# A change to a kernel

A Trainium2 kernel in Tile. Each change is traced through the code before it is run; then its result is given, and at the end why.

## The inputs

From the reference program:

~~~python
D_MODEL = 1024
BATCH = 1
SEQ = 1024
DEPTH = 2
CTX_LEN = 256
GRID_W = 64
N_MIXERS = 3
ROPE_BASE = 10000.0
EPS = 1e-6
BLOCK = 128
A_HEADS = 16
A_KV_HEADS = 4
A_GROUP = A_HEADS // A_KV_HEADS
A_HEAD_DIM = D_MODEL // A_HEADS
A_WIDTH = A_HEADS * A_HEAD_DIM
A_KV_WIDTH = A_KV_HEADS * A_HEAD_DIM
A_IN = 2 * A_WIDTH + 2 * A_KV_WIDTH
WINDOW = 128
B_HEADS = 16
B_NOPE = 64
B_ROPE = 32
B_V = 64
B_Q_LORA = D_MODEL // 2
B_KV_LORA = D_MODEL // 4
B_WIDTH = B_HEADS * B_V
B_IN = B_Q_LORA + B_KV_LORA + B_ROPE + B_WIDTH
C_INNER = 2 * D_MODEL
C_HEAD_DIM = 64
C_HEADS = C_INNER // C_HEAD_DIM
C_GROUPS = 4
C_HPG = C_HEADS // C_GROUPS
C_STATE = 128
C_CONV_K = 3
C_CHUNK = 128
C_CONV_DIM = C_INNER + 2 * C_GROUPS * C_STATE
C_IN = C_INNER + C_CONV_DIM + 2 * C_HEADS
DT_MIN = 1e-3
DT_MAX = 1e-1
kernel_name = "hybrid_interleaved_swa_mla_ssd_prefix_ctx"
F32 = jnp.float32
_drawn_inputs = setup_inputs
def setup_inputs(seed: int = 0) -> dict:
    key = jax.random.key(seed)
    ks = iter(jax.random.split(key, 40))
    def nrm(shape, scale):
        return jax.random.normal(next(ks), shape, jnp.float32) * scale
    def gain(shape):
        return 1.0 + nrm(shape, 0.05)
    D = D_MODEL
    n_a, n_b, n_c = (len(range(k, DEPTH, N_MIXERS)) for k in range(N_MIXERS))
    dt_cols = jnp.where(jnp.arange(C_IN) >= C_INNER + C_CONV_DIM, 0.1, 1.0).astype(jnp.float32)
    dt0 = jnp.exp(jax.random.uniform(next(ks), (n_c, 2, C_HEADS), jnp.float32, math.log(DT_MIN), math.log(DT_MAX)))
    a_init = jax.random.uniform(next(ks), (n_c, 2, C_HEADS), jnp.float32, 1.0, 16.0)
    return {
        "x": nrm((BATCH, SEQ, D), 1.0),
        "c": nrm((BATCH, D), 1.0),
        "ctx": nrm((BATCH, CTX_LEN, D), 1.0),
        "c_ctx": nrm((D,), 1.0),
        "ada_w": nrm((DEPTH, D, 3 * D), 0.5 * D ** -0.5),
        "ada_b": nrm((DEPTH, 3 * D), 0.02),
        "norm_g": gain((DEPTH, D)),
        "final_g": gain((D,)),
        "a_w_in": nrm((n_a, D, A_IN), D ** -0.5),
        "a_sink": nrm((n_a, A_HEADS), 1.0),
        "a_w_out": nrm((n_a, A_WIDTH, D), A_WIDTH ** -0.5),
        "b_w_in": nrm((n_b, D, B_IN), D ** -0.5),
        "b_q_norm": gain((n_b, B_Q_LORA)),
        "b_w_uq": nrm((n_b, B_Q_LORA, B_HEADS * (B_NOPE + B_ROPE)), B_Q_LORA ** -0.5),
        "b_kv_norm": gain((n_b, B_KV_LORA)),
        "b_w_ukv": nrm((n_b, B_KV_LORA, B_HEADS * (B_NOPE + B_V)), B_KV_LORA ** -0.5),
        "b_w_out": nrm((n_b, B_WIDTH, D), B_WIDTH ** -0.5),
        "c_w_in": nrm((n_c, D, C_IN), D ** -0.5) * dt_cols,
        "c_conv_w": nrm((n_c, C_CONV_K, C_CONV_DIM), C_CONV_K ** -0.5),
        "c_conv_b": nrm((n_c, C_CONV_DIM), 0.02),
        "c_dt_bias": dt0 + jnp.log(-jnp.expm1(-dt0)),
        "c_a_log": jnp.log(a_init),
        "c_d": 1.0 + nrm((n_c, C_HEADS), 0.1),
        "c_norm": gain((n_c, C_INNER)),
        "c_w_out": nrm((n_c, C_INNER, D), C_INNER ** -0.5),
    }
def setup_inputs(seed=0):
    import zlib
    import numpy as np
    out = dict(_drawn_inputs(seed))
    spreads = {}
    factors = {'ctx': 4.702,
     'ada_b': 8.0,
     'norm_g': 8.0,
     'a_sink': 8.0,
     'b_q_norm': 8.0,
     'b_w_uq': 4.357,
     'b_kv_norm': 8.0}
    for name, (base, spread) in spreads.items():
        noise = np.random.default_rng([zlib.crc32(name.encode()), seed]).standard_normal(out[name].shape)
        drawn = base * np.exp(spread * noise) if base else spread * noise
        out[name] = __import__('jax').numpy.asarray(drawn.astype(out[name].dtype))
    for name, factor in factors.items():
        out[name] = (out[name] * factor).astype(out[name].dtype)
    return out
~~~

## The kernel

This version passes the check below. Parts that the changes do not touch are left out, as marked.

~~~python
from contextlib import ExitStack
import numpy as np
import concourse.bass as bass
import concourse.tile as tile
from concourse import mybir
from concourse._compat import with_exitstack
F32 = mybir.dt.float32
F32R = mybir.dt.float32r
BF16 = mybir.dt.bfloat16
AF = mybir.ActivationFunctionType
ALU = mybir.AluOpType
AX = mybir.AxisListType
PSUM = bass.MemoryType.PSUM
DRAM = bass.MemoryType.DRAM
D = 1024
SEQ = 1024
CTX = 256
TOK = SEQ + CTX
NT = TOK // 128
NP = TOK // 256
EPS = 1e-6
KB = 256
R_KB = 152
F_KB = 52
NEG = -1e30
A_SCALE = 64 ** -0.5
B_SCALE = 96 ** -0.5
class Ring:
    def __init__(self, arena, offs_kb, words):
        self.bufs = [arena[:, int(o * KB) : int(o * KB) + words] for o in offs_kb]
        self.i = 0
    def next(self):
        b = self.bufs[self.i % len(self.bufs)]
        self.i += 1
        return b
def shp(ap, *dims):
    n = 1
    for d in dims:
        n *= d
    ap = ap[:, 0:n]
    if len(dims) == 1:
        return ap
    names = "abcdefg"[: len(dims)]
    kw = {c: d for c, d in zip(names[1:], dims[1:])}
    return ap.rearrange("p (" + " ".join(names) + ") -> p " + " ".join(names), **kw)
@with_exitstack
def kernel_body(ctx: ExitStack, tc: tile.TileContext, t, out, dbg=None):
    nc = tc.nc
    dbg = dbg or {}
    cpool = ctx.enter_context(tc.tile_pool(name="cpool", bufs=1))
    dpool = ctx.enter_context(tc.tile_pool(name="dpool", bufs=1, space=DRAM))
    ppool = ctx.enter_context(tc.tile_pool(name="ppool", bufs=1, space=PSUM))
    PB = ppool.tile([128, 8, 512], F32, name="PB")
    R = cpool.tile([128, R_KB * KB], F32R, name="arena_r")
    F = cpool.tile([128, F_KB * KB], F32, name="arena_f")
    ident = cpool.tile([128, 128], F32, name="ident")
    small = cpool.tile([128, 512], F32, name="small")
    krF = cpool.tile([128, NT, 32], F32, name="krF")
    q0_d = dpool.tile([TOK, D], F32, name="q0_d")
    g0_d = dpool.tile([8, 128, TOK], F32, name="g0_d")
    x1_d = dpool.tile([TOK, D], F32, name="x1_d")
    q1_d = dpool.tile([SEQ, 16 * 96], F32, name="q1_d")
    g1_d = dpool.tile([8, 128, SEQ], F32, name="g1_d")
    og_d = dpool.tile([8, 128, SEQ], F32, name="og_d")
    gate_d = dpool.tile([2, 2, D], F32, name="gate_d")
    load = nc.sync.dma_start
    load2 = nc.scalar.dma_start
    def r_at(kb, *dims):
        n = int(np.prod(dims))
        return shp(R[:, int(kb * KB) : int(kb * KB) + n], *dims)
    def f_at(kb, *dims):
        n = int(np.prod(dims))
        return shp(F[:, int(kb * KB) : int(kb * KB) + n], *dims)
    _so = [0]
    def sm(n):
        o = _so[0]
        _so[0] += n
        assert _so[0] <= 512
        return small[:, o : o + n]
    class Banks:
        def __init__(self, *banks):
            self.banks = banks
            self.i = 0
        def __call__(self):
            b = self.banks[self.i % len(self.banks)]
            self.i += 1
            if isinstance(b, int):
                return PB[:, b, :]
            return PB[:, b[0] : b[0] + 2, :].rearrange("p a b -> p (a b)")
    pss = Banks(0, 1, 2, 3, 4, 5)
    pst = Banks(6, 7)
    def split(hi, lo, src, lo_eng=None):
        nc.scalar.copy(hi, src)
        (lo_eng or nc.vector).tensor_sub(lo, src, hi.bitcast(F32))
    def mm3(o, a, b, first, last):
        (ah, al), (bh, bl) = a, b
        nc.tensor.matmul(o, ah, bh, start=first, stop=False)
        nc.tensor.matmul(o, al, bh, start=False, stop=False)
        nc.tensor.matmul(o, ah, bl, start=False, stop=last)
    cc = sm(16)
    load(out=cc, in_=t["cc"])
    sc = sm(16)
    nc.vector.memset(sc, 0.0)
    nc.scalar.activation(sc, sc, AF.Silu)
    nc.scalar.activation(sc, cc, AF.Silu)
    sc = shp(sc, 8, 2)
    sel = shp(sm(4), 2, 2)
    nc.vector.memset(sel, 0.0)
    for i in range(2):
        nc.vector.memset(sel[:, i, i : i + 1], 1.0)
    mhalf = sm(1)
    nc.vector.memset(mhalf, -0.5)
    adab = shp(sm(48), 2, 24)
    ng = shp(sm(16), 2, 8)
    sink8 = sm(16)
    def load_small():
        load2(out=ident, in_=t["ident"])
        load2(out=adab, in_=t["adab_col"].rearrange("p (l j) -> p l j", l=2))
        load2(out=ng, in_=t["norm_g_col"].rearrange("p (l j) -> p l j", l=2))
        load2(out=sink8, in_=t["a_sink"].partition_broadcast(128))
        nc.vector.tensor_scalar_mul(sink8, sink8, 1.0 / A_SCALE)
    class AdaLN:
        def __init__(self, layer):
            self.layer = layer
            self.A = shp(sm(16), 8, 2)
            self.B = shp(sm(16), 8, 2)
        def product(self, cb, stage, res):
            ps = pss()
            for k in range(0, 8, 2):
                w = shp(stage.next(), 2, 512)
                src = t["ada_w"][self.layer, k * 128 : k * 128 + 256, cb * 512 : cb * 512 + 512]
                src = src.rearrange("(k p) n -> p k n", p=128)
                if k == 0 and cb == 2:
                    for i in range(2):
                        load(out=w[:, i, :], in_=src[:, i, :])
                else:
                    load(out=w, in_=src)
# ... lines 138 to 140 left out
            yield
        def product_vec(self, cb, stage, acc, res):
            nw = 1 if self.layer == 1 and cb >= 4 else 2
            accs = [acc.next() for _ in range(nw)]
# ... lines 145 to 156 left out
            res.append(ps)
        def half(self, what, prod, tmp):
            l = self.layer
            rows = []
# ... lines 161 to 178 left out
        def gate(self, cb, prod, tmp):
            l = self.layer
            res = []
            yield from prod(cb, res)
            ps = res[0]
            m = tmp.next()
            load2(out=m[0:2], in_=t["ada_b"][l, cb * 512 : cb * 512 + 512].partition_broadcast(2))
            nc.vector.tensor_add(m[0:2], ps[0:2], m[0:2])
            load2(out=gate_d[l, :, (cb - 4) * 512 : (cb - 4) * 512 + 512], in_=m[0:2])
    def build_x(p, src, xr, xtr, junk):
        xt = shp(xtr.next(), 8, 256)
        for j in range(2):
# ... lines 191 to 197 left out
            for q in range(2):
                ps = shp(pst(), 4, 128)
                for c in range(4):
                    nc.tensor.transpose(ps[:, c, :], x[:, (4 * q + c) * 128 : (4 * q + c + 1) * 128], ident)
                nc.scalar.copy(xt[:, 4 * q : 4 * q + 4, j * 128 : j * 128 + 128], ps)
        return xt
    def build_h(p, xt, hT, A, B, fast=False):
        w = 1 if p == 0 else 0
        for k in range(8):
            nc.vector.tensor_scalar(xt[:, k, :], xt[:, k, :], A[:, k, w : w + 1], B[:, k, w : w + 1], ALU.mult, ALU.add)
            if k % 2:
                hi = hT[:, 0, k - 1 : k + 1, :]
                nc.scalar.copy(hi, xt[:, k - 1 : k + 1, :])
                eng = nc.vector if fast or k % 4 == 1 else nc.gpsimd
                eng.tensor_sub(hT[:, 1, k - 1 : k + 1, :], xt[:, k - 1 : k + 1, :], hi.bitcast(F32))
    class SmallRing:
        def __init__(self, n, w):
            self.t = shp(sm(n * w), n, w)
            self.n = n
            self.i = 0
        def __call__(self):
            b = self.t[:, self.i % self.n, :]
            self.i += 1
            return b
    sm_ring = SmallRing(24, 4)
    sm_ring8 = SmallRing(6, 8)
    sm_ring12 = SmallRing(6, 12)
    def load_w(dst, src, stage, nk, n, lo_eng=None, col0=0):
        per = max(1, 512 // n)
        for k in range(0, nk, per):
            st = shp(stage.next(), per, n)
            load(out=st, in_=src[k * 128 : (k + per) * 128, col0 : col0 + n].rearrange("(k p) n -> p k n", p=128))
            split(dst[:, 0, k : k + per, :], dst[:, 1, k : k + per, :], st, lo_eng or nc.gpsimd)
    def rope(o, u, cos, sin, nh, dim, tmp):
        hf = dim // 4
        nc.vector.tensor_mul(o, u, cos.unsqueeze(1).to_broadcast([128, nh, dim]))
        uv = u.rearrange("p h (a b c) -> p h a b c", a=2, b=2)
        sv = sin.rearrange("p (a b c) -> p a b c", a=2, b=2)
        tv = tmp.rearrange("p h (a b c) -> p h a b c", a=2, b=2)
        for b in range(2):
            nc.vector.tensor_mul(
                tv[:, :, :, b, :],
                uv[:, :, :, 1 - b, :],
                sv[:, :, b, :].unsqueeze(1).to_broadcast([128, nh, 2, hf]),
            )
        nc.gpsimd.tensor_add(o, o, tmp)
    hT = [r_at(16 * p, 2, 8, 256) for p in range(NP)]
    wst = [80, 96]
    kT = r_at(112, 4, TOK)
    V = r_at(132, NT, 4, 128)
    cosa = f_at(0, 8, 64)
# ... lines 249 to 257 left out
    def src0(i):
        if i < 2:
            return t["ctx"][i * 128 : i * 128 + 128, :]
        return t["x"][(i - 2) * 128 : (i - 1) * 128, :]
    w_in = t["a_w_in"]
    blocks = [1280, 1024, 0, 256, 512, 768, 1536, 1792, 2048, 2304]
    wt = {}
    def fetch(bi, eng=None):
        wt[bi] = r_at(wst[bi % 2], 2, 8, 256)
        load_w(wt[bi], w_in, stg, 8, 256, lo_eng=eng, col0=blocks[bi])
# ... lines 268 to 273 left out
    for _ in s1:
        pass
    fetch(0, nc.vector)
    for _ in ada0.half(0, prod0, mtmp):
# ... lines 278 to 281 left out
    def ada_vec():
        stage = Ring(F, [14, 16, 18, 20], 512)
        acc = Ring(F, [22, 24, 26, 28], 512)
        tmp = Ring(F, [30, 32], 512)
        for cb in (4, 5):
            yield from ada0.gate(cb, lambda c, res: ada0.product_vec(c, stage, acc, res), tmp)
        vec = lambda c, res: ada1.product_vec(c, stage, acc, res)
        for what in (1, 0):
            yield from ada1.half(what, vec, tmp)
        for cb in (4, 5):
            yield from ada1.gate(cb, vec, tmp)
    ada_steps = ada_vec()
    def proj_a(bi, p):
        c0 = blocks[bi]
        W = wt[bi]
# ... lines 297 to 337 left out
        def rest():
            for ti, kk in kks:
                pt = shp(pst(), 4, 128)
                for hh in range(4):
                    nc.tensor.transpose(pt[:, hh, :], kk[:, hh].rearrange("p b c -> p (b c)"), ident)
                nc.scalar.copy(kT[:, :, ti * 128 : ti * 128 + 128], pt)
# ... lines 344 to 350 left out
    rbr = Ring(F, [42, 47], 256)
    or1, or2, rtr = (Ring(F, [o], 256) for o in (43, 44, 45))
    Pr = Ring(F, [14 + 2.5 * i for i in range(8)], 640)
# ... lines 354 to 358 left out
    qtr = Ring(R, [80, 84], 1024)
# ... lines 360 to 363 left out
    psv = Banks(5)
    def load_wo(Wo, src, ring, engs):
        i = 0
        for k in range(8):
            for c in range(2):
                st = ring.next()
                load(out=st, in_=src[k * 128 : k * 128 + 128, c * 512 : c * 512 + 512])
                cs = slice(c * 512, c * 512 + 512)
                split(Wo[k][:, 0, cs], Wo[k][:, 1, cs], st, engs[i % len(engs)])
                i += 1
    class UnitA:
        def __init__(self, ti, g):
            self.ti, self.g = ti, g
            self.isx = ti >= 2
            self.k0, self.k1 = max(2, ti - 1), min(NT - 1, ti + 1)
            self.nloc = (self.k1 - self.k0 + 1) if self.isx else 0
            self.chunks = (list(range(self.k0, self.k1 + 1)) if self.isx else []) + [0, 1]
            self.m = len(self.chunks)
            self.nk = self.m * 128
            self.Ps = []
            self.PT = {}
        def prep(self):
            ti, g = self.ti, self.g
            qd = shp(qr.next(), 4, 2, 64)
            for b in range(2):
                load(
                    out=qd[:, :, b, :],
                    in_=q0_d[ti * 128 : ti * 128 + 128, g * 256 : g * 256 + 256].rearrange("p (h d) -> p h d", h=4),
                )
            self.gt = shp(gr.next(), 2, 128)
            load(out=self.gt, in_=g0_d[2 * g : 2 * g + 2, :, ti * 128 : ti * 128 + 128].rearrange("c p n -> p c n"))
            pq = shp(pst3(), 4, 128)
            for h in range(4):
                nc.tensor.transpose(pq[:, h, :], qd[:, h].rearrange("p b c -> p (b c)"), ident)
            self.qT = shp(qtr.next(), 2, 4, 128)
            split(self.qT[:, 0], self.qT[:, 1], pq)
            self.mx, self.nm, self.den, self.esk = sm_ring(), sm_ring(), sm_ring(), sm_ring()
        def score(self, h):
            g, qT = self.g, self.qT
            P = Pr.next()
            self.Ps.append(P)
            sk = sink8[:, 4 * g + h : 4 * g + h + 1]
            nl = self.nloc * 128
            parts = [(nl, 256, 0, 0)]
            if nl:
                parts.append((0, nl, self.k0 * 128, (self.k0 - (self.ti - 1)) * 128))
            mx = None
            for i, (po, n, ko, mo) in enumerate(parts):
                S = pss3()[:, 0:n]
                nc.tensor.matmul(S, qT[:, 0, h, :], kT[:, g, ko : ko + n], start=True, stop=False)
                nc.tensor.matmul(S, qT[:, 1, h, :], kT[:, g, ko : ko + n], start=False, stop=True)
                prev = sk if mx is None else mx
                mx = (self.mx if i == 0 else self.esk)[:, h : h + 1]
                o, mk = P[:, po : po + n], mask[:, mo : mo + n]
                if i == 0:
                    mk = zeros
                nc.vector.tensor_tensor_reduce(o, S, mk, 1.0, prev, ALU.add, ALU.max, mx)
            nm = self.nm[:, h : h + 1]
            nc.vector.tensor_scalar_mul(nm, mx, -A_SCALE)
            nc.scalar.activation(
                P[:, 0 : self.nk], P[:, 0 : self.nk], AF.Exp, bias=nm, scale=A_SCALE, accum_out=self.den[:, h : h + 1]
            )
        def post(self):
            g, esk = self.g, self.esk
            nc.vector.scalar_tensor_tensor(esk, sink8[:, 4 * g : 4 * g + 4], A_SCALE, self.nm, ALU.mult, ALU.add)
            nc.scalar.activation(esk, esk, AF.Exp)
        def post2(self):
            den = self.den
            nc.vector.tensor_add(den, den, self.esk)
            nc.vector.reciprocal(den, den)
            self.rb = rbr.next()
            nc.vector.tensor_copy(shp(self.rb, 4, 64), den.unsqueeze(2).to_broadcast([128, 4, 64]))
        def T(self, ci):
            pt = shp(pst3(), 4, 128)
            for h in range(4):
                nc.tensor.transpose(pt[:, h, :], self.Ps[h][:, ci * 128 : ci * 128 + 128], ident)
            PT = shp(ptr.next(), 2, 512)
            split(shp(PT[:, 0], 4, 128), shp(PT[:, 1], 4, 128), pt)
            self.PT[ci] = PT
        def PV(self, ci):
            if ci == 0:
                self.pv = psv()
            PT = self.PT.pop(ci)
            for s in range(2):
                nc.tensor.matmul(
                    self.pv, V[:, self.chunks[ci], self.g, :], PT[:, s],
                    start=ci == 0 and s == 0, stop=ci == self.m - 1 and s == 1,
                )
        def fin(self, og):
            self.og = og
            pvv = self.pv.rearrange("p (j e q) -> p j e q", j=2, e=2)
            o, o2 = shp(or1.next(), 2, 128), shp(or2.next(), 2, 128)
            for e, a, b in ((0, 0, 64), (1, 64, 0)):
                nc.scalar.copy(o[a : a + 64], pvv[b : b + 64, :, e, :])
                nc.scalar.copy(o2[a : a + 64], pvv[a : a + 64, :, e, :])
            self.o, self.o2 = o, o2
        def fin2(self, fast=False):
            g, og = self.g, self.og
            o, o2 = self.o, self.o2
            rt = shp(pst3(), 4, 128)
            for j in range(2):
                nc.tensor.transpose(rt[:, j, :], self.rb[:, j * 128 : j * 128 + 128], ident)
            rs = shp(rtr.next(), 2, 128)
            nc.scalar.copy(rs, rt[:, 0:2, :])
            eng = nc.vector if fast else nc.gpsimd
            eng.tensor_add(o, o, o2)
            eng.tensor_mul(rs, rs, self.gt)
            eng.tensor_mul(o, o, rs)
            hi = og[:, 0, 2 * g : 2 * g + 2, :]
            eng.tensor_copy(hi, o)
            eng.tensor_sub(og[:, 1, 2 * g : 2 * g + 2, :], o, hi.bitcast(F32))
    def outproj(ti, og, last=False):
        x = xr0.next()
        load(out=x, in_=src0(ti))
        gate = gx if ti >= 2 else gc
        cs = [slice(c * 512, c * 512 + 512) for c in range(2)]
# ... lines 480 to 494 left out
        load(out=x1_d[ti * 128 : ti * 128 + 128, :], in_=x)
    units = [UnitA(ti, g) for ti in (2, 0, 3, 1, 4, 5, 6, 7, 8, 9) for g in range(4)]
# ... lines 497 to 525 left out
    tq = iter([(u, c) for u in units for c in range(u.m)])
    def next_T():
        n = next(tq, None)
        if n:
            n[0].T(n[1])
    for _ in range(2):
# ... lines 532 to 535 left out
    for ui, u in enumerate(units):
# ... lines 537 to 540 left out
        nu = units[ui + 1] if ui + 1 < len(units) else None
        nnu = units[ui + 2] if ui + 2 < len(units) else None
# ... lines 543 to 590 left out
    def src1(i):
        return x1_d[i * 128 : i * 128 + 128, :]
# ... lines 593 to 596 left out
    wt1 = {}
    def fetch1(bi, eng=None):
        kind, c0, n = blocks1[bi]
        nk = 4 if kind == "uq" else 8
        wt1[bi] = r_at(wst1[bi % 2], 2, nk, n)
        load_w(wt1[bi], t["b_w_uq"] if kind == "uq" else w_in1, stg, nk, n, lo_eng=eng, col0=c0)
    def rstd(ps, n, st):
        nc.scalar.activation(junk[:, 0:n], ps, AF.Square, accum_out=st[:, 0:1])
        nc.gpsimd.tensor_scalar(st[:, 1:2], st[:, 0:1], 1.0 / n, EPS, ALU.mult, ALU.add)
        nc.gpsimd.tensor_tensor(st[:, 2:3], st[:, 1:2], mhalf, ALU.pow)
        return st[:, 2:3]
    fetch1(0, nc.vector)
    xts = {0: build_x(0, src1, xr, xtr, junk)}
    build_h(0, xts.pop(0), hT1[0], ada1.A, ada1.B, fast=True)
    xts[1] = build_x(1, src1, xr, xtr, junk)
    build_h(1, xts.pop(1), hT1[1], ada1.A, ada1.B, fast=True)
    load2(out=cosb, in_=t["cos_b"].rearrange("p (t d) -> p t d", t=8))
    load2(out=sinb, in_=t["sin_b"].rearrange("p (t d) -> p t d", t=8))
    for _ in last_outproj:
# ... lines 616 to 621 left out
    def flush(n=0):
        while len(pend) > n:
            pend.pop(0)()
    def kv_tile(ti):
        p, j = ti // 2, ti % 2
        W = wt1[0]
# ... lines 628 to 646 left out
        def rest():
            pt = pst()
            for c in range(2):
                nc.tensor.transpose(pt[:, c * 128 : c * 128 + 128], e[:, c * 128 : c * 128 + 128], ident)
            ts = slice(ti * 128, ti * 128 + 128)
            split(ckvT[:, 0, :, ts], ckvT[:, 1, :, ts], shp(pt[:, 0:256], 2, 128))
# ... lines 653 to 667 left out
        def rest():
            pt = shp(pst(), 4, 128)
            for c in range(4):
                nc.tensor.transpose(pt[:, c, :], e[:, c * 128 : c * 128 + 128], ident)
            ts = slice(ti * 128, ti * 128 + 128)
            split(cqT[0][:, :, ts], cqT[1][:, :, ts], pt)
        pend.append(rest)
    def uq_tile(bi, ti):
        c0 = blocks1[bi][1]
        W = wt1[bi]
        ts = slice(ti * 128, ti * 128 + 128)
# ... lines 679 to 686 left out
        load(out=q1_d[ts, c0 : c0 + 384].rearrange("p (h d) -> p h d", h=4), in_=e)
    def g_tile(bi, p):
        c0 = blocks1[bi][1]
        W = wt1[bi]
        ps = PB[:, 5, :] if bi >= 9 and p == 4 else pss()
        for j in range(2):
            for k in range(8):
                mm3(
                    ps[:, j * 256 : j * 256 + 256],
                    [W[:, s, k, j * 128 : j * 128 + 128] for s in range(2)],
                    [hT1[p][:, s, k, :] for s in range(2)],
                    k == 0, k == 7,
                )
        gg = ev.next()
        nc.scalar.activation(gg, ps, AF.Silu)
        ch = (c0 - 800) // 128
        load(out=g1_d[ch : ch + 2, :, (p - 1) * 256 : p * 256].rearrange("c p n -> p c n"), in_=shp(gg, 2, 256))
    for ti in range(NT):
# ... lines 705 to 711 left out
    for ti in range(8):
# ... lines 713 to 719 left out
        for ti in range(8):
            uq_tile(bi, ti)
        fetch1(bi + 2)
    for k in range(2):
        for c in range(4):
            st = stg.next()[:, 0:512]
            load(out=st, in_=t["b_w_ukv"][k * 128 : k * 128 + 128, c * 512 : c * 512 + 512])
            dst = ukK if c < 2 else ukV
            cs = slice((c % 2) * 512, (c % 2) * 512 + 512)
            split(dst[:, 0, k, cs], dst[:, 1, k, cs], st, nc.gpsimd)
    for bi in (7, 8):
        for p in range(1, NP):
# ... lines 732 to 736 left out
    ]
    kTb = [r_at(o, 2, TOK) for o in (0, 16, 26)]
    qtr = Ring(R, [10, 36, 40], 1024)
    ptr = Ring(R, [44, 48, 52, 56], 1024)
    Pr = Ring(F, [14, 19, 24, 36, 0, 5, 29, 47], 1280)
    qlr = Ring(F, [41], 1536)
    glr = Ring(F, [10], 512)
    otr = Ring(F, [12], 512)
    rbr = Ring(F, [34, 35], 256)
    KEYB = ((0, 512), (512, 512), (1024, 256))
    pss4 = Banks(0, 1, 2, 3)
    pst4 = Banks(4, 6, 7)
    psv = Banks(5)
    def make_kr(bufs):
        for c0, cn in ((0, 4), (4, 4), (8, 2)):
            pt = pst4()
            for c in range(cn):
                nc.tensor.transpose(pt[0:32, c * 128 : c * 128 + 128], krF[:, c0 + c, :], ident)
            for i in bufs:
                kt = kTb[i]
                ts = slice(c0 * 128, (c0 + cn) * 128)
                split(kt[64:96, 0, ts], kt[64:96, 1, ts], pt[0:32, 0 : cn * 128])
    def make_V(quad):
        Vq = Vb[quad % 2]
        for tp in range(NP):
            ps = pst4()
            for j in range(2):
                ti = 2 * tp + j
                for k in range(2):
                    mm3(
                        ps[:, j * 256 : j * 256 + 256],
                        [ckvT[:, s, k, ti * 128 : ti * 128 + 128] for s in range(2)],
                        [ukV[:, s, k, quad * 256 : quad * 256 + 256] for s in range(2)],
                        k == 0, k == 1,
                    )
            for j in range(2):
                u = shp(ps[:, j * 256 : j * 256 + 256], 4, 64)
                split(Vq[2 * tp + j][:, :, 0:64], Vq[2 * tp + j][:, :, 64:128], u)
            yield
    def make_K(pair):
        for n0, n in ((0, 512), (512, 512), (1024, 256)):
            ps = pst4()
            for k in range(2):
                mm3(
                    ps[:, 0:n],
                    [ukK[:, s, k, pair * 128 : pair * 128 + 128] for s in range(2)],
                    [ckvT[:, s, k, n0 : n0 + n] for s in range(2)],
                    k == 0, k == 1,
                )
            for e in range(2):
                kt = kTb[(2 * pair + e) % 3]
                split(kt[0:64, 0, n0 : n0 + n], kt[0:64, 1, n0 : n0 + n], ps[64 * e : 64 * e + 64, 0:n])
            yield
    WoB = [r_at(o, 2, 1024) for o in (134, 142, 114, 122, 64, 72, 80, 88)]
    class UnitB:
        def __init__(self, i):
            self.i = i
            self.pair, self.half, self.e = i // 4, i // 2 % 2, i % 2
            self.h = 2 * self.pair + self.e
            self.Ps = []
            self.PT = {}
        def prep(self):
            pair, half, e = self.pair, self.half, self.e
            if half == 0 and e == 0:
                UnitB.ql = shp(qlr.next(), 8, 192)
                load(out=UnitB.ql, in_=q1_d[:, pair * 192 : pair * 192 + 192].rearrange("(t p) d -> p t d", p=128))
            pq = pst4()
            for b in range(4):
                nc.tensor.transpose(
                    pq[0:96, b * 128 : b * 128 + 128], UnitB.ql[:, half * 4 + b, e * 96 : e * 96 + 96], ident
                )
            self.qT = shp(qtr.next(), 2, 512)
            split(self.qT[0:96, 0], self.qT[0:96, 1], pq[0:96])
            self.den = shp(sm_ring12(), 4, 3)
        def score(self, b):
            kt = kTb[self.h % 3]
            q = [self.qT[0:96, s, b * 128 : b * 128 + 128] for s in range(2)]
            P = Pr.next()
            self.Ps.append(P)
            mx = sm_ring()
            Ss = []
            for i, (n0, n) in enumerate(KEYB):
                S = pss4()[:, 0:n]
                Ss.append(S)
                mm3(S, q, [kt[0:96, s, n0 : n0 + n] for s in range(2)], True, True)
                nc.vector.reduce_max(mx[:, i : i + 1], S, AX.X)
            nc.vector.reduce_max(mx[:, 3:4], mx[:, 0:3], AX.X, negate=True)
            for i, (n0, n) in enumerate(KEYB):
                nc.scalar.activation(
                    P[:, n0 : n0 + n], Ss[i], AF.Exp, bias=mx[:, 3:4], accum_out=self.den[:, b, i : i + 1]
                )
            if b == 3:
                if self.e == 0:
                    UnitB.rec = sm_ring8()
                self.rec = UnitB.rec
                r = self.rec[:, self.e * 4 : self.e * 4 + 4]
                nc.vector.reduce_sum(r, self.den, AX.X)
                nc.vector.reciprocal(r, r)
        def T(self, c):
            pt = pst4()
            for b in range(4):
                nc.tensor.transpose(pt[:, b * 128 : b * 128 + 128], self.Ps[b][:, c * 128 : c * 128 + 128], ident)
            PT = shp(ptr.next(), 2, 512)
            split(PT[:, 0], PT[:, 1], pt)
            self.PT[c] = PT
        def PV(self, c):
            if c == 0:
                self.pv = psv()
            PT = self.PT.pop(c)
            Vq = Vb[(self.pair // 2) % 2]
            for s in range(2):
                nc.tensor.matmul(
                    self.pv, Vq[c][:, 2 * (self.pair % 2) + self.e, :], PT[:, s],
                    start=c == 0 and s == 0, stop=c == NT - 1 and s == 1,
                )
        def fin(self):
            if self.e == 0:
                UnitB.o = otr.next()
                UnitB.gt = glr.next()
                load(out=UnitB.gt, in_=g1_d[self.pair, :, self.half * 512 : self.half * 512 + 512])
            o, gt, pv = UnitB.o, UnitB.gt, self.pv
            a, b2 = (slice(0, 64), slice(64, 128)) if self.e == 0 else (slice(64, 128), slice(0, 64))
            nc.scalar.copy(o[a], pv[b2])
            nc.vector.tensor_add(o[a], pv[a], o[a])
            if self.e == 0:
                return
            rec = self.rec.rearrange("p (e b) -> p b e", e=2).unsqueeze(3)
            rt = pst4()
            for b in range(0, 4, 2):
                rb = shp(rbr.next(), 2, 2, 64)
                nc.gpsimd.tensor_copy(rb, rec[:, b : b + 2].to_broadcast([128, 2, 2, 64]))
                for i in range(2):
                    o1 = (b + i) * 128
                    nc.tensor.transpose(rt[:, o1 : o1 + 128], rb[:, i].rearrange("p e d -> p (e d)"), ident)
            nc.vector.tensor_mul(gt, gt, rt)
            nc.gpsimd.tensor_mul(gt, o, gt)
            load(out=og_d[self.pair, :, self.half * 512 : self.half * 512 + 512], in_=gt)
    gx1 = f_at(14, 1024)
    fg = f_at(18, 1024)
    ogl = Ring(F, [22], 1024)
    yr = Ring(F, [26, 36], 512)
    xr1 = Ring(F, [38, 42, 47], 1024)
    junk1 = f_at(28, 256).bitcast(BF16)
    ogr1 = Ring(R, [0, 26], 2048)
    pso1 = Banks(0, 1, 2, 3)
    def out_tiles():
        load2(out=gx1, in_=gate_d[1, 0, :].partition_broadcast(128))
        load2(out=fg, in_=t["final_g"].partition_broadcast(128))
        for ti in range(8):
            ts = slice(ti * 128, ti * 128 + 128)
            o = shp(ogl.next(), 8, 128)
            load(out=o, in_=og_d[:, :, ts].rearrange("c p n -> p c n"))
            og = shp(ogr1.next(), 2, 8, 128)
            split(og[:, 0], og[:, 1], o)
            x = xr1.next()
            load(out=x, in_=x1_d[256 + ti * 128 : 384 + ti * 128, :])
            st = sm_ring()
            for c in range(2):
                cs = slice(c * 512, c * 512 + 512)
                ps = pso1()
                for k in range(8):
                    mm3(ps, [og[:, s, k, :] for s in range(2)], [WoB[k][:, s, cs] for s in range(2)], k == 0, k == 7)
                    if k % 4 == 3:
                        yield
                y = yr.next()
                nc.vector.tensor_mul(y, ps, gx1[:, cs])
                nc.vector.tensor_add(x[:, cs], x[:, cs], y)
                nc.scalar.activation(junk1, x[:, cs], AF.Square, accum_out=st[:, c : c + 1])
            nc.gpsimd.tensor_add(st[:, 2:3], st[:, 0:1], st[:, 1:2])
            nc.gpsimd.tensor_scalar(st[:, 2:3], st[:, 2:3], 1.0 / D, EPS, ALU.mult, ALU.add)
            nc.gpsimd.tensor_tensor(st[:, 3:4], st[:, 2:3], mhalf, ALU.pow)
            for c in range(2):
                cs = slice(c * 512, c * 512 + 512)
                nc.vector.scalar_tensor_tensor(x[:, cs], x[:, cs], st[:, 3:4], fg[:, cs], ALU.mult, ALU.mult)
                load(out=out[ts, cs], in_=x[:, cs])
    NU = 32
    units = [UnitB(i) for i in range(NU)]
    vk = make_V(0)
    for p in range(1, NP):
        if p == 4:
            next(vk, None)
            make_kr((0, 1))
            for _ in make_K(0):
                pass
            units[0].prep()
        g_tile(9, p)
        if p == 3:
            next(vk)
            next(vk)
        if p == 4:
            next(vk)
            next(vk)
            next(vk, None)
            for b in range(4):
                units[0].score(b)
        g_tile(10, p)
    make_kr((2,))
    units[1].prep()
    units[1].score(0)
    LAG = 2
    SCORE_AT = (0, 3, 5)
    ts = [(u, c) for u in units for c in range(NT)]
    tq = iter(ts)
    def next_T():
        n = next(tq, None)
        if n:
            n[0].T(n[1])
    for _ in range(LAG):
        next_T()
    out_fill = out_tiles()
    for ui, u in enumerate(units):
        nu = units[ui + 1] if ui + 1 < NU else None
        nnu = units[ui + 2] if ui + 2 < NU else None
        fill = iter(())
        if ui % 4 == 2 and u.pair < 7:
            fill = make_K(u.pair + 1)
        if ui % 8 in (4, 5) and u.pair < 7:
            if ui % 8 == 4:
                vfill = make_V(u.pair // 2 + 1)
            fill = vfill
        for c in range(NT):
            if nu and c in SCORE_AT:
                nu.score(SCORE_AT.index(c) + 1)
            if c == 4 and nnu:
                nnu.prep()
            next_T()
            u.PV(c)
            if c == NT - LAG and nnu:
                nnu.score(0)
            if c % 3 == 1:
                next(fill, None)
            if ui == NU - 3 and c == 5:
                load_wo(WoB, t["b_w_out"], Ring(F, [41, 43, 45], 512), [nc.gpsimd])
            if ui == NU - 1:
                next(out_fill, None)
        u.fin()
    for _ in out_fill:
        pass
_OUT = (1, SEQ, D)
def _rope_tables(dim):
    f = np.float32
    nf = dim // 4
    inv = (f(10000.0) ** (-np.arange(nf, dtype=f) / f(nf))).astype(f)
    row = np.repeat(np.arange(SEQ // 64), 64).astype(f)
    col = (np.arange(SEQ) % 64).astype(f)
    ar = row[:, None] * inv
    ac = col[:, None] * inv
    ang = np.concatenate([ar, ar, ac, ac], axis=-1)
    sign = np.concatenate([-np.ones(nf, f), np.ones(nf, f)] * 2)
    return np.cos(ang).astype(f), (np.sin(ang) * sign).astype(f)
def _arrays(a):
    g = lambda n: np.ascontiguousarray(np.asarray(a[n]))
    cos_a, sin_a = _rope_tables(64)
    cos_b, sin_b = _rope_tables(32)
    qi = np.arange(128)[:, None]
    kj = np.arange(384)[None, :]
    mask = np.where(np.abs(kj - 128 - qi) <= 128, 0.0, NEG).astype(np.float32)
    tab = lambda v: v.reshape(8, 128, -1).transpose(1, 0, 2).reshape(128, -1)
# ... lines 995 to 1022 left out
def kernel(**inputs):
# ... lines 1024 to 1027 left out
    t = {
        k: nc.dram_tensor(k, v.shape, mybir.dt.from_np(v.dtype), kind="ExternalInput").ap() for k, v in arrays.items()
    }
    out = nc.dram_tensor("out", (SEQ, D), F32, kind="ExternalOutput").ap()
# ... lines 1032 to 1036 left out
~~~

## The check

Each version is built for the chip and then run in the instruction-level simulator with its race detector on. The run must end, and the outputs must be finite and agree with the reference within bounds. A version can fail by a data race, a semaphore race, a deadlock, NaN or inf, wrong values, a read of memory that it has not written, or a refusal by the build. The simulator fills memory that was never written with NaN and refuses most reads of bytes that still belong to an earlier tile. Tile gives a tile its slot at its first write; tiles of one tag take their slots in the order in which the code first writes them, while other ready work may be reordered; a deadlock over slots is found when the kernel is built.

## Change 1, to the kernel above

~~~diff
--- before.py
+++ after.py
@@ -110,6 +110,9 @@
         nc.vector.memset(sel[:, i, i : i + 1], 1.0)
     mhalf = sm(1)
     nc.vector.memset(mhalf, -0.5)
+    const = sm(2)
+    nc.vector.memset(const[:, 0:1], 1.0)
+    nc.vector.memset(const[:, 1:2], 0.0)
     adab = shp(sm(48), 2, 24)
     ng = shp(sm(16), 2, 8)
     sink8 = sm(16)
@@ -220,8 +223,6 @@
             self.i += 1
             return b
     sm_ring = SmallRing(24, 4)
-    sm_ring8 = SmallRing(6, 8)
-    sm_ring12 = SmallRing(6, 12)
     def load_w(dst, src, stage, nk, n, lo_eng=None, col0=0):
         per = max(1, 512 // n)
         for k in range(0, nk, per):
@@ -738,24 +739,32 @@
     kTb = [r_at(o, 2, TOK) for o in (0, 16, 26)]
     qtr = Ring(R, [10, 36, 40], 1024)
     ptr = Ring(R, [44, 48, 52, 56], 1024)
-    Pr = Ring(F, [14, 19, 24, 36, 0, 5, 29, 47], 1280)
-    qlr = Ring(F, [41], 1536)
-    glr = Ring(F, [10], 512)
-    otr = Ring(F, [12], 512)
-    rbr = Ring(F, [34, 35], 256)
+    Er = Ring(F, [14, 16, 18, 20, 22, 24], 512)
+    accr = Ring(F, [26, 28, 36, 38, 40], 512)
+    qlr = Ring(F, [45, 30], 1536)
+    glr = Ring(F, [0, 2], 512)
+    otr = Ring(F, [4, 8], 1024)
+    recr = Ring(F, [12], 512)
+    half1 = f_at(44, 2, 128)
     KEYB = ((0, 512), (512, 512), (1024, 256))
-    pss4 = Banks(0, 1, 2, 3)
-    pst4 = Banks(4, 6, 7)
-    psv = Banks(5)
+    psm = PB[:, 0:3, :].rearrange("p a b -> p (a b)")
+    pst4 = Banks(3, 4, 5)
+    psv = Banks(6)
+    psx = Banks(7)
     def make_kr(bufs):
         for c0, cn in ((0, 4), (4, 4), (8, 2)):
-            pt = pst4()
+            pt = psx()
             for c in range(cn):
                 nc.tensor.transpose(pt[0:32, c * 128 : c * 128 + 128], krF[:, c0 + c, :], ident)
             for i in bufs:
                 kt = kTb[i]
                 ts = slice(c0 * 128, (c0 + cn) * 128)
                 split(kt[64:96, 0, ts], kt[64:96, 1, ts], pt[0:32, 0 : cn * 128])
+        for i in bufs:
+            for s in range(2):
+                nc.vector.tensor_copy(kTb[i][96:97, s, :], const[96:97, s : s + 1].to_broadcast([1, TOK]))
+    def zero_q(i):
+        nc.vector.tensor_copy(shp(qtr.bufs[i], 2, 512)[96:97, 1, :], const[96:97, 1:2].to_broadcast([1, 512]))
     def make_V(quad):
         Vq = Vb[quad % 2]
         for tp in range(NP):
@@ -774,7 +783,7 @@
                 split(Vq[2 * tp + j][:, :, 0:64], Vq[2 * tp + j][:, :, 64:128], u)
             yield
     def make_K(pair):
-        for n0, n in ((0, 512), (512, 512), (1024, 256)):
+        for n0, n in KEYB:
             ps = pst4()
             for k in range(2):
                 mm3(
@@ -791,54 +800,52 @@
     class UnitB:
         def __init__(self, i):
             self.i = i
-            self.pair, self.half, self.e = i // 4, i // 2 % 2, i % 2
+            self.pair, self.e, self.half = i // 4, i // 2 % 2, i % 2
             self.h = 2 * self.pair + self.e
-            self.Ps = []
             self.PT = {}
         def prep(self):
             pair, half, e = self.pair, self.half, self.e
             if half == 0 and e == 0:
                 UnitB.ql = shp(qlr.next(), 8, 192)
                 load(out=UnitB.ql, in_=q1_d[:, pair * 192 : pair * 192 + 192].rearrange("(t p) d -> p t d", p=128))
-            pq = pst4()
+            pq = psx()
             for b in range(4):
                 nc.tensor.transpose(
                     pq[0:96, b * 128 : b * 128 + 128], UnitB.ql[:, half * 4 + b, e * 96 : e * 96 + 96], ident
                 )
             self.qT = shp(qtr.next(), 2, 512)
             split(self.qT[0:96, 0], self.qT[0:96, 1], pq[0:96])
-            self.den = shp(sm_ring12(), 4, 3)
-        def score(self, b):
+            self.mx = sm_ring()
+        def top(self, b):
             kt = kTb[self.h % 3]
-            q = [self.qT[0:96, s, b * 128 : b * 128 + 128] for s in range(2)]
-            P = Pr.next()
-            self.Ps.append(P)
-            mx = sm_ring()
-            Ss = []
-            for i, (n0, n) in enumerate(KEYB):
-                S = pss4()[:, 0:n]
-                Ss.append(S)
-                mm3(S, q, [kt[0:96, s, n0 : n0 + n] for s in range(2)], True, True)
-                nc.vector.reduce_max(mx[:, i : i + 1], S, AX.X)
-            nc.vector.reduce_max(mx[:, 3:4], mx[:, 0:3], AX.X, negate=True)
-            for i, (n0, n) in enumerate(KEYB):
-                nc.scalar.activation(
-                    P[:, n0 : n0 + n], Ss[i], AF.Exp, bias=mx[:, 3:4], accum_out=self.den[:, b, i : i + 1]
+            for n0, n in KEYB:
+                nc.tensor.matmul(
+                    psm[:, n0 : n0 + n], self.qT[0:96, 0, b * 128 : b * 128 + 128], kt[0:96, 0, n0 : n0 + n],
+                    start=True, stop=True,
                 )
-            if b == 3:
-                if self.e == 0:
-                    UnitB.rec = sm_ring8()
-                self.rec = UnitB.rec
-                r = self.rec[:, self.e * 4 : self.e * 4 + 4]
-                nc.vector.reduce_sum(r, self.den, AX.X)
-                nc.vector.reciprocal(r, r)
-        def T(self, c):
-            pt = pst4()
+            nc.vector.reduce_max(self.mx[:, b : b + 1], psm[:, 0:TOK], AX.X, negate=True)
+        def shift(self):
+            pm = psx()
             for b in range(4):
-                nc.tensor.transpose(pt[:, b * 128 : b * 128 + 128], self.Ps[b][:, c * 128 : c * 128 + 128], ident)
+                nc.tensor.transpose(pm[0:1, b * 128 : b * 128 + 128], self.mx[:, b : b + 1], ident)
+            nc.scalar.copy(self.qT[96:97, 0], pm[0:1])
+        def score(self, c):
+            kt = kTb[self.h % 3]
+            S = pst4()
+            cs = slice(c * 128, c * 128 + 128)
+            mm3(S, [kt[0:97, s, cs] for s in range(2)], [self.qT[0:97, s] for s in range(2)], True, True)
+            E = Er.next()
+            nc.scalar.activation(E, S, AF.Exp)
             PT = shp(ptr.next(), 2, 512)
-            split(PT[:, 0], PT[:, 1], pt)
+            split(PT[:, 0], PT[:, 1], E)
             self.PT[c] = PT
+            if c == 0:
+                self.E0 = E
+            elif c == 1:
+                self.acc = accr.next()
+                nc.gpsimd.tensor_add(self.acc, self.E0, E)
+            else:
+                nc.gpsimd.tensor_add(self.acc, self.acc, E)
         def PV(self, c):
             if c == 0:
                 self.pv = psv()
@@ -850,26 +857,29 @@
                     start=c == 0 and s == 0, stop=c == NT - 1 and s == 1,
                 )
         def fin(self):
-            if self.e == 0:
-                UnitB.o = otr.next()
-                UnitB.gt = glr.next()
-                load(out=UnitB.gt, in_=g1_d[self.pair, :, self.half * 512 : self.half * 512 + 512])
-            o, gt, pv = UnitB.o, UnitB.gt, self.pv
+            if self.e == 0 and self.half == 0:
+                UnitB.o = shp(otr.next(), 2, 512)
+                UnitB.accs = {}
+            UnitB.accs[self.e, self.half] = self.acc
+            self.o = UnitB.o[:, self.half, :]
+            pv, o = self.pv, self.o
             a, b2 = (slice(0, 64), slice(64, 128)) if self.e == 0 else (slice(64, 128), slice(0, 64))
             nc.scalar.copy(o[a], pv[b2])
             nc.vector.tensor_add(o[a], pv[a], o[a])
+            if self.e == 1:
+                self.gt = glr.next()
+                load(out=self.gt, in_=g1_d[self.pair, :, self.half * 512 : self.half * 512 + 512])
+                self.ac2 = [UnitB.accs[e, self.half] for e in range(2)]
+        def fin2(self):
             if self.e == 0:
                 return
-            rec = self.rec.rearrange("p (e b) -> p b e", e=2).unsqueeze(3)
-            rt = pst4()
-            for b in range(0, 4, 2):
-                rb = shp(rbr.next(), 2, 2, 64)
-                nc.gpsimd.tensor_copy(rb, rec[:, b : b + 2].to_broadcast([128, 2, 2, 64]))
-                for i in range(2):
-                    o1 = (b + i) * 128
-                    nc.tensor.transpose(rt[:, o1 : o1 + 128], rb[:, i].rearrange("p e d -> p (e d)"), ident)
-            nc.vector.tensor_mul(gt, gt, rt)
-            nc.gpsimd.tensor_mul(gt, o, gt)
+            pd = psx()
+            for e in range(2):
+                nc.tensor.matmul(pd, half1[:, e, :], self.ac2[e], start=e == 0, stop=e == 1)
+            rec, gt = recr.next(), self.gt
+            nc.vector.reciprocal(rec, pd)
+            nc.vector.tensor_mul(gt, gt, rec)
+            nc.gpsimd.tensor_mul(gt, self.o, gt)
             load(out=og_d[self.pair, :, self.half * 512 : self.half * 512 + 512], in_=gt)
     gx1 = f_at(14, 1024)
     fg = f_at(18, 1024)
@@ -910,6 +920,7 @@
                 nc.vector.scalar_tensor_tensor(x[:, cs], x[:, cs], st[:, 3:4], fg[:, cs], ALU.mult, ALU.mult)
                 load(out=out[ts, cs], in_=x[:, cs])
     NU = 32
+    LAG = 3
     units = [UnitB(i) for i in range(NU)]
     vk = make_V(0)
     for p in range(1, NP):
@@ -918,58 +929,68 @@
             make_kr((0, 1))
             for _ in make_K(0):
                 pass
+            zero_q(0)
             units[0].prep()
         g_tile(9, p)
         if p == 3:
             next(vk)
             next(vk)
         if p == 4:
+            for b in range(4):
+                units[0].top(b)
             next(vk)
             next(vk)
             next(vk, None)
-            for b in range(4):
-                units[0].score(b)
+            units[0].shift()
         g_tile(10, p)
+    zero_q(1)
+    zero_q(2)
+    for e in range(2):
+        for b in range(2):
+            nc.vector.memset(half1[:, e, b * 64 : b * 64 + 64], 1.0 if e == b else 0.0)
     make_kr((2,))
     units[1].prep()
-    units[1].score(0)
-    LAG = 2
-    SCORE_AT = (0, 3, 5)
-    ts = [(u, c) for u in units for c in range(NT)]
-    tq = iter(ts)
-    def next_T():
-        n = next(tq, None)
+    sq = iter([(u, c) for u in units for c in range(NT)])
+    def next_score():
+        n = next(sq, None)
         if n:
-            n[0].T(n[1])
-    for _ in range(LAG):
-        next_T()
+            n[0].score(n[1])
+    for i in range(LAG):
+        next_score()
+        if i < 2:
+            units[1].top(i)
     out_fill = out_tiles()
+    kfill = vfill = iter(())
     for ui, u in enumerate(units):
         nu = units[ui + 1] if ui + 1 < NU else None
         nnu = units[ui + 2] if ui + 2 < NU else None
-        fill = iter(())
-        if ui % 4 == 2 and u.pair < 7:
-            fill = make_K(u.pair + 1)
-        if ui % 8 in (4, 5) and u.pair < 7:
-            if ui % 8 == 4:
-                vfill = make_V(u.pair // 2 + 1)
-            fill = vfill
+        if ui % 4 == 1 and u.pair < 7:
+            kfill = make_K(u.pair + 1)
+        if ui % 8 == 4 and u.pair < 7:
+            vfill = make_V(u.pair // 2 + 1)
         for c in range(NT):
-            if nu and c in SCORE_AT:
-                nu.score(SCORE_AT.index(c) + 1)
-            if c == 4 and nnu:
+            if nu and c in (1, 3):
+                nu.top(2 + c // 2)
+            if nu and c == 5:
+                nu.shift()
+            if nnu and c == 3:
                 nnu.prep()
-            next_T()
+            if nnu and c in (6, 8):
+                nnu.top((c - 6) // 2)
+            next_score()
             u.PV(c)
-            if c == NT - LAG and nnu:
-                nnu.score(0)
-            if c % 3 == 1:
-                next(fill, None)
+            if c == 2 and ui:
+                units[ui - 1].fin2()
+            if (ui % 4 == 1 and c == 8) or (ui % 4 == 2 and c in (0, 2)):
+                next(kfill, None)
+            if ui % 8 in (4, 5) and c in (1, 4, 7):
+                next(vfill, None)
             if ui == NU - 3 and c == 5:
-                load_wo(WoB, t["b_w_out"], Ring(F, [41, 43, 45], 512), [nc.gpsimd])
-            if ui == NU - 1:
+                load_wo(WoB, t["b_w_out"], Ring(F, [45, 47, 49], 512), [nc.gpsimd])
+            if ui == NU - 1 and c > 2:
                 next(out_fill, None)
         u.fin()
+    units[-1].fin2()
     for _ in out_fill:
         pass
 _OUT = (1, SEQ, D)
~~~

### Trace

1. Hunks in order.
- `const = sm(2)`: columns 1.0 and 0.0. `sm_ring8` and `sm_ring12` go.
- F rings: `Er` six 2 KiB slots at 14..26; `accr` at 26, 28, 36, 38, 40; `qlr` at 45, 30; `glr` at 0, 2; `otr` at 4, 8; `recr` at 12; `half1` at 44.
- PSUM: `psm` banks 0-2, `pst4` 3-5, `psv` 6, `psx` 7.
- `make_kr` fills row 96 of K with 1 and 0; `zero_q` clears row 96 of the low q half.
- `UnitB`: e and half swap bits; `top` finds an approximate maximum, `shift` puts it in q row 96, and `score(c)` makes transposed scores, exp, split and a running sum.
- `fin`/`fin2`: denominators come through a `half1` matmul.
- Main loop: LAG 3, new places for top, shift, prep and make_K; `out_fill` is advanced at `ui == NU - 1 and c > 2`.

2. Small space. The change adds 2 words of `small` and removes 48 + 72. `recr` ends at 14 KiB and `qlr` at 51 of 52. These close.

3. Does row 96 work? The product has K rows (1, 0) and q rows (shift, 0). The terms of `mm3` are 1·shift + 0·shift + 1·0. The shift is one value per query, so its float32r rounding cancels between numerator and denominator. `zero_q(0)` precedes `units[0].prep()`, and `zero_q(1)`, `zero_q(2)` precede `units[1].prep()`. Later preps write rows 0:96 only. `shift` writes row 96 of the high half before each unit's scores. Partition starts 96 and 0 are quadrant starts. This closes.

4. PSUM legality. `top` writes 512, 512 and 256 columns, each matmul inside one bank. `reduce_max` reads PSUM as a single input. `pd` takes two fp32 matmuls into bank 7 with start on e == 0 only. GpSimd adds only SBUF tiles (`acc`, `E`). This closes.

5. PT and q rings. Three scores precede the loop, so trip c makes score c+3 before `PV(c)`. PT slots c..c+3 are four live slots in a ring of four. Unit i uses q slot i%3; `prep` of ui+2 at c == 3 overwrites unit ui-1, whose last score was at c == 6 of that earlier unit. Tops at 6, 8, 1, 3 precede shift at 5, and the next unit's score 0 comes at c == 7. This closes.

6. K rotation. `make_K(pair+1)` first runs at ui%4 == 1, c == 8, and overwrites slot (2·pair+3)%3, the slot of head 2·pair. That head's last score is at ui%4 == 1, c == 6. The remaining pieces come at c 0 and 2 of the next unit; the first new `top` is at c == 6. V gets six advances for five pieces before the next quad. These close.

7. accr rotation. Unit 4p's sum lives until `fin2` at ui 4p+3, c == 2. Its slot is taken again by unit 4p+5 at ui 4p+4, c == 8. This closes for inner units.

8. Does the tail, `out_tiles`, meet live buffers? The old code had finished all `score(b)` calls of unit 31 during unit 30. Now unit 31's scores run during its own trips: c = 0..6 makes scores 3..9. At c == 3 score 6 is made, then `next(out_fill, None)` starts `out_tiles`.

9. K. The first og is `ogr1.next()`, R offset 0, 2048 words. Unit 31 has pair 7, e 1, so h = 15, and `kTb[15 % 3]` is `kTb[0]`, R offset 0, 2560 words: high 0..1279, low 1280..2559. The split writes words 0..2047. Scores 7, 8, 9 follow at c = 4, 5, 6. Score 7 reads high words 896..1023, which are now og's high chunk 7. Scores 8 and 9 read high words 1024..1279, which are og's low chunks 0 and 1. Dependency tracking orders these accesses as written, so no race arises; the scores simply read the wrong contents.

10. What value does score 7 give? Row 96 should hold 1.0 and now holds a gated attention output, so the shift is multiplied by an arbitrary signed number. The inputs scale `b_q_norm` by 8, `b_w_uq` by 4.357 and `b_kv_norm` by 8. The exp carries no scale, so `B_SCALE` must already sit in q (the line is in a left-out part). Then q entries are about 35 · 0.1 = 3.6, k and v about 8, true scores spread about 200, and the row maximum is several hundred. Gated outputs of size about 3 give a dot with q of spread about 100, plus (about ±3) · (minus several hundred). Where that output is negative, the argument is over 1000. fp32 exp overflows above about 88.7, so many of the 128 × 512 entries become inf.

11. Where inf goes: `split(PT[:, 0], PT[:, 1], E)` computes inf − inf, which is NaN in the low half. `PV(7)` multiplies it into `self.pv`, then `fin` and `fin2` store it in og_d[7] for queries 512..1023, and the output product mixes it into whole rows.

12. F memory at the same place. `gx1` is F 14..18, loaded at c == 3. Score indices 318 and 319 take `Er` slots 0 and 1, at 14 and 16, at c = 5 and 6, so exponentials replace the gate. `tensor_mul(y, ps, gx1[:, cs])` runs from c = 5 on, so output values are wrong as well. Unit 29's sum is `accr` slot 4 at 40..42, covered by `xr1`'s first slot 38..42 before the last `fin2`. Unit 31's sum at 28 is hit by `junk1`. These are further faults.

13. Start-up. `ql` at 45..51 is live while `g_tile` still uses `ev`, whose placement is left out; nothing is concluded there. The `half1` memsets precede its first use. `load_wo` staging at 45..51 begins at ui 29, c 5; unit 31's prep from `ql` was at ui 29, c 3. Pair 7 uses qlr slot 7%2 = 1, at 30, so this closes.

14. Weighing. The overlaps in steps 9 and 12 follow from program order and happen on every schedule. All are ordered accesses, so neither a race nor a build refusal is the likely report. By themselves they give wrong finite values, but score 7 loses its shift row and overflows at these input scales, then turns to NaN in the split. The forecast is non-finite values, with plain wrong values as the alternative should the overflow not occur.

Verdict before the run: it produces NaN or inf (chance of passing: 3 in 100).

### Result

The version produced NaN or inf.

~~~text
NonfiniteError: dt.float32@PB_63_set+2048:[[4096, 128], [1, 512]]_acted has 32315 nonfinite elements, 49.30877685546875%
~~~

## Trying a fix

Steps 9 to 12 found it. Offset 2048 is `PB` bank 4; score 7 of unit 31 is `pst4` call 361 from zero, hence that bank. Its Exp gives 32315 nonfinites of 65536. Repair: start `out_tiles` after score 9, and keep `xr1` and `junk1` off sums 40 and 28.

~~~diff
--- before.py
+++ after.py
@@ -886,6 +886,6 @@
     ogl = Ring(F, [22], 1024)
     yr = Ring(F, [26, 36], 512)
-    xr1 = Ring(F, [38, 42, 47], 1024)
-    junk1 = f_at(28, 256).bitcast(BF16)
+    xr1 = Ring(F, [47, 38, 42], 1024)
+    junk1 = f_at(30, 256).bitcast(BF16)
     ogr1 = Ring(R, [0, 26], 2048)
     pso1 = Banks(0, 1, 2, 3)
@@ -988,5 +988,5 @@
             if ui == NU - 3 and c == 5:
                 load_wo(WoB, t["b_w_out"], Ring(F, [45, 47, 49], 512), [nc.gpsimd])
-            if ui == NU - 1 and c > 2:
+            if ui == NU - 1 and c > 5:
                 next(out_fill, None)
         u.fin()
~~~

At c == 6 score 9 precedes the first advance, so `kTb[0]`, `Er` and bank 3 are finished with. Four advances stay within output tile 0, using x at 47..51 and `junk1` at 30..31; the sums at 40 and 28 and `half1` at 44 survive until the last `fin2`. F still ends at 51 of 52. The main risk is the left-out placement of `ev` against `ql` at 45, which would show as wrong values. Chance of passing: 85 in 100.

The patched version passed the check.

The run confirms that the three edits together pass; the patched version was not run on a chip, and no run tested an edit alone. The patch cures the fault: no `out_tiles` write precedes score 9, and the live sums keep their words. It gives up three of the last unit's seven advances, those at trips 3 to 5, so more of the output product now follows the last `fin2` in the code. The `ev` risk was a guess at a left-out line; no wrong values appeared.

## Why change 1 failed

A buffer placed by hand may be given new contents only after the last read of the old ones. That rule comes from the code: `r_at` and `f_at` cut plain slices of one arena, and accesses to shared words are kept in the order written, so an overwrite placed before a read is carried out faithfully. Before the change, unit 31's scores were all issued by the end of unit 30, ahead of `out_tiles`, and that protected `kTb[0]`. A chip would be harmed: the code orders the overwrite before the read (not run).

The trace in hindsight. The real cause was reached, in steps 8 to 10, and these deciding steps hold. Step 10's magnitudes were estimates, resting partly on a left-out line; the result settles that the overflow happens. Step 11's NaN in the split was not reached, since the run stopped at the exp. The wrong reads of step 12 come later in the code than the failing exp, and no run showed them apart. Step 12 missed one more fault of the same kind: the fifth of the seven advances, at trip 7, starts output tile 1, whose x takes `xr1`'s second slot, 42..46, over `half1` at 44, which the last `fin2` still reads. Four advances stay in tile 0, so the patch removes this as well. In the patched version, `gx1` stays at 14, but its first load comes at trip 6, after score 319 at the same trip; `xr1` starts at 47 and `junk1` is at 30, away from the sums of units 29 and 31.

To carry over. When a change moves reads of a hand-placed buffer later, such as scores made just in time instead of a unit ahead, list every tail buffer placed over it and compare its first write with the new last read, trip by trip.
